# A change to a kernel

A Trainium2 kernel in Tile for eight cores. Each change is traced through the code before it is run; then its result is given, and at the end why.

## The inputs

From the reference program:

~~~python
D_MODEL = 1024
BATCH = 1
SEQ = 256
DEPTH = 1
DEC_BATCH = 1
DEC_SEQ = 1024
PAST_LEN = 128
GLA_HEADS = 4
GLA_DK = 64
GLA_DV = 128
GLA_QK_WIDTH = GLA_HEADS * GLA_DK
GLA_WIDTH = GLA_HEADS * GLA_DV
GLA_GATE_RANK = 16
GLA_GATE_TAU = 16.0
GLA_CHUNK = 64
RWKV_HEAD = 64
RWKV_WIDTH = D_MODEL - GLA_WIDTH
RWKV_HEADS = RWKV_WIDTH // RWKV_HEAD
RWKV_DECAY_RANK = 64
RWKV_AAA_RANK = 64
RWKV_GATE_RANK = 128
RWKV_GN_EPS = 64e-5
MIX_WIDTH = GLA_WIDTH + RWKV_WIDTH
GLA_SPLITS = (GLA_QK_WIDTH, GLA_QK_WIDTH, GLA_WIDTH, GLA_WIDTH, GLA_GATE_RANK, GLA_GATE_RANK)
RWKV_SPLITS = (RWKV_WIDTH, RWKV_WIDTH, RWKV_WIDTH, RWKV_DECAY_RANK, RWKV_DECAY_RANK, RWKV_AAA_RANK, RWKV_GATE_RANK)
GLA_COLS = sum(GLA_SPLITS)
RWKV_COLS = sum(RWKV_SPLITS)
IN_COLS = GLA_COLS + RWKV_COLS
D_FF = 2816
MEM_TOKENS = 256
MEM_HEADS = 4
MEM_HEAD_DIM = D_MODEL // MEM_HEADS
LN_EPS = 1e-5
DEEPNORM_ALPHA = (2.0 * DEPTH) ** 0.25
DEEPNORM_BETA = (8.0 * DEPTH) ** -0.25
~~~

The reference program's inputs, by name, type and shape, before any split over the cores:

~~~text
x_prompt: bfloat16 [1, 256, 1024]
x_sample: bfloat16 [1, 1024, 1024]
mem_prompt: bfloat16 [1, 256, 1024]
mem_sample: bfloat16 [1, 256, 1024]
ffn1_w_in: bfloat16 [1, 1024, 5632]
ffn1_w_out: bfloat16 [1, 2816, 1024]
ln_ffn1_g: bfloat16 [1, 1024]
ln_ffn1_b: bfloat16 [1, 1024]
mix_w_in: bfloat16 [1, 1024, 3424]
gla_gate_up_fwd: bfloat16 [1, 16, 256]
gla_gate_b_fwd: bfloat16 [1, 256]
gla_gate_up_bwd: bfloat16 [1, 16, 256]
gla_gate_b_bwd: bfloat16 [1, 256]
gla_norm_g: bfloat16 [1, 512]
rwkv_mu_prev: bfloat16 [1, 1856]
rwkv_mu_next: bfloat16 [1, 1856]
rwkv_w0_fwd: bfloat16 [1, 512]
rwkv_w_up_fwd: bfloat16 [1, 64, 512]
rwkv_w0_bwd: bfloat16 [1, 512]
rwkv_w_up_bwd: bfloat16 [1, 64, 512]
rwkv_a0: bfloat16 [1, 512]
rwkv_a_up: bfloat16 [1, 64, 512]
rwkv_g_up: bfloat16 [1, 128, 512]
rwkv_k_k: bfloat16 [1, 512]
rwkv_k_a: bfloat16 [1, 512]
rwkv_r_k: bfloat16 [1, 8, 64]
rwkv_lnx_g: bfloat16 [1, 512]
rwkv_lnx_b: bfloat16 [1, 512]
mix_w_out: bfloat16 [1, 1024, 1024]
ln_mix_g: bfloat16 [1, 1024]
ln_mix_b: bfloat16 [1, 1024]
mem_ln_g: bfloat16 [1, 1024]
mem_ln_b: bfloat16 [1, 1024]
ca_w_q: bfloat16 [1, 1024, 1024]
ca_w_kv: bfloat16 [1, 1024, 2048]
ca_w_o: bfloat16 [1, 1024, 1024]
ln_ca_g: bfloat16 [1, 1024]
ln_ca_b: bfloat16 [1, 1024]
ffn2_w_in: bfloat16 [1, 1024, 5632]
ffn2_w_out: bfloat16 [1, 2816, 1024]
ln_ffn2_g: bfloat16 [1, 1024]
ln_ffn2_b: bfloat16 [1, 1024]
~~~

## The kernel

This version passes the check below. Parts that the changes do not touch are left out, as marked.

~~~python
import math
import numpy as np
import ml_dtypes
from concourse import mybir
import concourse.bass as bass
ACT = mybir.ActivationFunctionType
ALU = mybir.AluOpType
BF = mybir.dt.bfloat16
F32 = mybir.dt.float32
HF = mybir.dt.float16
U16 = mybir.dt.uint16
P = 128
GROUPS = [list(range(8))]
ALPHA = 2.0 ** 0.25
NT = 164
NFF = 22
DECAY_SCALE = -math.exp(-0.5)
DUMP = None
def dump(name, ap):
    if DUMP is not None:
        DUMP(name, ap)
def input_shard_spec():
    return {}
def _consts():
    cols, parts, off = {}, [], 0
    def add(name, a):
        nonlocal off
        full = np.zeros((P, a.shape[1]), np.float32)
        full[: a.shape[0]] = a
        cols[name] = (off, a.shape[1])
        parts.append(full)
        off += a.shape[1]
# ... lines 33 to 56 left out
    for l in range(7):
        m = 1 << l
        lo = ((r // (2 * m) == c // (2 * m)) & ((r // m) % 2 == 1) & ((c // m) % 2 == 0)).astype(np.float32)
        add(f"lv{l}_0", lo)
        add(f"lv{l}_1", lo.T)
    return cols, np.concatenate(parts, 1).astype(ml_dtypes.bfloat16)
def kernel(tc, ins, outs):
    nc = tc.nc
    V, S, T, G = nc.vector, nc.scalar, nc.tensor, nc.gpsimd
    ccols, cdata = _consts()
    cdram = nc.inline_tensor(cdata, name="consts_tab")
    pm = np.ones((8, P, 2), np.float32)
    pm[0, :, 0] = 0
    pm[7, :, 1] = 0
    mdram = nc.inline_tensor(pm, name="edge_tab")
    pid = nc.sync.partition_id()
    from contextlib import ExitStack
    es = ExitStack()
    with es:
        pool = es.enter_context(tc.sbuf_pool(name="main", bufs=1))
        wpool = es.enter_context(tc.sbuf_pool(name="wts", bufs=1))
        psp = es.enter_context(tc.psum_pool(name="ps", bufs=1))
        def ps(shape, dt=F32, tag="ps", bufs=6):
            return psp.tile(shape, dt, name="ps_" + tag, tag=tag, bufs=bufs)
        def sb(shape, dt, name, tag=None, bufs=1):
            return pool.tile(shape, dt, name=name, tag=tag or name, bufs=bufs)
        def wtile(shape, name):
            return wpool.tile(shape, BF, name=name, tag="w", bufs=5)
        def mm(out, lhsT, rhs, start=True, stop=True, **kw):
            T.matmul(out, lhsT, rhs, start=start, stop=stop, **kw)
        xs = sb([P, 1024], BF, "xs", tag="sgS")
        xp = sb([36, 1024], BF, "xp", tag="sgP")
        X, XP = ins["x_sample"][0], ins["x_prompt"][0]
        nc.sync.dma_start(out=xs[:], in_=X[bass.ds(pid * 128, 128), :])
        nc.sync.dma_start(out=xp[1:33, :], in_=XP[bass.ds(pid * 32, 32), :])
        nc.sync.dma_start(out=xp[0:1, :], in_=XP[bass.ds((pid * 32 + 255) % 256, 1), :])
        nc.sync.dma_start(out=xp[33:34, :], in_=XP[bass.ds((pid * 32 + 32) % 256, 1), :])
        nc.sync.dma_start(out=xp[34:35, :], in_=X[bass.ds((pid * 128 + 1023) % 1024, 1), :])
        nc.sync.dma_start(out=xp[35:36, :], in_=X[bass.ds((pid * 128 + 128) % 1024, 1), :])
        ct = sb([P, cdata.shape[1]], BF, "consts")
        nc.scalar.dma_start(out=ct[:, 0:P], in_=cdram[:, 0:P])
        nc.scalar.dma_start(out=ct[:, P:], in_=cdram[:, P:])
        def C(name):
            o, n = ccols[name]
            return ct[:, o : o + n]
        edge = sb([P, 2], F32, "edge")
        nc.sync.dma_start(out=edge[:], in_=mdram[bass.ds(pid, 1), :, :].rearrange("o p c -> (o p) c"))
        def ffn_in_load(w, c):
            wt = wtile([P, 8, 2, 256], "win")
            for h in range(2):
                nc.sync.dma_start(
                    out=wt[:, :, h, :],
                    in_=w[:, h * 2816 + c * 256 : h * 2816 + (c + 1) * 256].rearrange("(k p) f -> p k f", p=P),
                )
            return wt
        ident = C("ident")
        identH = sb([P, P], HF, "identH")
        G.tensor_copy(identH[:], ident)
        va = sb([P, P], BF, "va")
        vb = sb([P, P], BF, "vb")
        V.memset(va[:], 0.0)
        V.memset(vb[:], 0.0)
        pcol = {}
        row = [0, 0]
        def vec(which, name, n=None):
            t = (va, vb)[which]
            ap = ins[name][tuple(slice(None) for _ in ins[name].shape)].flatten()
            n = n or ap.shape[0]
            k = n // P
            r0 = row[which]
            G.dma_start(out=t[r0 : r0 + k, :], in_=ap[0 : k * P].rearrange("(r c) -> r c", c=P))
            pcol[name] = (which, r0)
            row[which] += k
        for nme in ["ln_ffn1_g", "ln_ffn1_b", "mem_ln_g", "mem_ln_b", "ln_mix_g", "ln_mix_b", "ln_ca_g", "ln_ca_b",
                    "ln_ffn2_g", "ln_ffn2_b"]:
            vec(0, nme)
        for nme in ["rwkv_mu_prev", "rwkv_mu_next"]:
            ap = ins[nme][tuple(slice(None) for _ in ins[nme].shape)].flatten()
            r0 = row[1]
            G.dma_start(out=vb[r0 : r0 + 13, :], in_=ap[0:1664].rearrange("(r c) -> r c", c=P))
            G.dma_start(out=vb[r0 + 13 : r0 + 14, 0:64], in_=ap[1664:1728].rearrange("(r c) -> r c", c=64))
            G.dma_start(out=vb[r0 + 14 : r0 + 15, :], in_=ap[1728:1856].rearrange("(r c) -> r c", c=P))
            pcol[nme] = (1, r0)
            row[1] += 15
        for nme in ["rwkv_k_k", "rwkv_k_a", "rwkv_a0", "rwkv_r_k", "rwkv_lnx_g", "rwkv_lnx_b", "gla_norm_g"]:
            vec(1, nme)
        pva = sb([P, P], F32, "pva")
        pvb = sb([P, P], F32, "pvb")
        for t, o in ((va, pva), (vb, pvb)):
            pt = ps([P, P], BF)
            T.transpose(pt[:], t[:], ident)
            V.tensor_copy(o[:], pt[:])
        def pv(name, k=0, n=1, rows=slice(0, P)):
            which, r0 = pcol[name]
            return (pva, pvb)[which][rows, r0 + k : r0 + k + n]
        xT = sb([P, 8, NT], BF, "xT", tag="mixT")
        pt = ps([P, 8, P], BF)
        for k in range(8):
            T.transpose(pt[:, k, :], xs[:, k * P : (k + 1) * P], ident)
        V.tensor_copy(xT[:, :, 1:129], pt[:])
        pt = ps([P, 8, 36], BF)
        for k in range(8):
            T.transpose(pt[:, k, :], xp[:, k * P : (k + 1) * P], ident[0:36, 0:36])
        V.tensor_copy(xT[:, :, 130:164], pt[:, :, 0:34])
        V.tensor_copy(xT[:, :, 0:1], pt[:, :, 34:35])
        V.tensor_copy(xT[:, :, 129:130], pt[:, :, 35:36])
        def ffn(w_in, w_out, xin, n, zout):
            hT = sb([P, NFF, NT], HF, "hT")
            for c in range(11):
                wt = ffn_in_load(w_in, c)
                pg = ps([P, 2, n])
                pu = ps([P, 2, n])
                for which, pp in ((0, pg), (1, pu)):
                    for j in range(2):
                        for k in range(8):
                            mm(pp[:, j, :], wt[:, k, which, j * P : (j + 1) * P], xin(k), k == 0, k == 7)
                sg = sb([P, 2, n], HF, "sg", bufs=2)
                S.activation(sg[:], pg[:], ACT.Silu)
                V.tensor_tensor(hT[:, 2 * c : 2 * c + 2, 0:n], sg[:], pu[:], ALU.mult)
            for c in range(4):
                po = ps([P, 2, n])
                for j2 in range(2):
                    wt = wtile([P, NFF, P], "wout")
                    o = c * 256 + j2 * P
                    nc.sync.dma_start(out=wt[:], in_=w_out[:, o : o + P].rearrange("(j p) f -> p j f", p=P))
                    for j in range(NFF):
                        mm(po[:, j2, :], wt[:, j, :], hT[:, j, 0:n], j == 0, j == NFF - 1)
                zout(c, po)
        def layer_norm(z, n, g, b, out, eps):
            sq = sb([P, 8, NT], BF, "lnsq")
            for c in range(4):
                V.tensor_tensor(sq[:, 2 * c : 2 * c + 2, 0:n], z[:, 2 * c : 2 * c + 2, 0:n], z[:, 2 * c : 2 * c + 2, 0:n], ALU.mult)
            s1 = ps([P, n], tag="st", bufs=2)
            s2 = ps([P, n], tag="st", bufs=2)
            for k in range(8):
                mm(s1[:], C("ones1k"), z[:, k, 0:n], k == 0, k == 7)
            for k in range(8):
                mm(s2[:], C("ones1k"), sq[:, k, 0:n], k == 0, k == 7)
            mean = sb([P, NT], HF, "lnmean")
            msq = sb([P, NT], F32, "lnmsq")
            var = sb([P, NT], F32, "lnvar")
            rstd = sb([P, NT], HF, "lnrstd")
            V.tensor_copy(mean[:, 0:n], s1[:])
            S.activation(msq[:, 0:n], s1[:], ACT.Square)
            V.scalar_tensor_tensor(var[:, 0:n], s2[:], float(eps), msq[:, 0:n], ALU.add, ALU.subtract)
            V.tensor_scalar(var[:, 0:n], var[:, 0:n], float(eps), None, ALU.max)
            S.activation(var[:, 0:n], var[:, 0:n], ACT.Ln)
            S.activation(rstd[:, 0:n], var[:, 0:n], ACT.Exp, scale=-0.5)
            tt = sb([P, 8, NT], HF, "lnt", tag="lnsq")
            for c in range(4):
                sl = slice(2 * c, 2 * c + 2)
                V.tensor_tensor(tt[:, sl, 0:n], z[:, sl, 0:n], mean[:, 0:n].unsqueeze(1).broadcast_to([P, 2, n]), ALU.subtract)
                V.tensor_tensor(tt[:, sl, 0:n], tt[:, sl, 0:n], rstd[:, 0:n].unsqueeze(1).broadcast_to([P, 2, n]), ALU.mult)
                for k in range(2 * c, 2 * c + 2):
                    V.tensor_scalar(out(k), tt[:, k, 0:n], pv(g, k), pv(b, k), ALU.mult, ALU.add)
        z1 = sb([P, 8, NT], HF, "z")
        def z_ffn1(c, po):
            V.scalar_tensor_tensor(z1[:, 2 * c : 2 * c + 2, :], po[:], 0.5 / ALPHA, xT[:, 2 * c : 2 * c + 2, :], ALU.mult, ALU.add)
        ffn(ins["ffn1_w_in"][0], ins["ffn1_w_out"][0], lambda k: xT[:, k, :], NT, z_ffn1)
        x1T = sb([P, 8, NT], HF, "x1T")
        layer_norm(z1, NT, "ln_ffn1_g", "ln_ffn1_b", lambda k: x1T[:, k, :], 1e-5 / ALPHA ** 2)
        for col, e in ((0, 0), (130, 0), (129, 1), (163, 1)):
            V.tensor_scalar(x1T[:, :, col], x1T[:, :, col], edge[:, e : e + 1], None, ALU.mult)
        dump("x1T", x1T[:])
        mT = sb([P, 8, 512], HF, "mT", tag="hT")
        for s4 in range(4):
            src = (ins["mem_prompt"], ins["mem_sample"])[s4 // 2][0]
            mt = sb([P, 1024], BF, "memt", bufs=2)
            nc.sync.dma_start(out=mt[:], in_=src[(s4 % 2) * P : (s4 % 2 + 1) * P, :])
            st = sb([P, 2, 6], F32, "memst", bufs=2)
            for hh in range(2):
                V.bn_stats(st[:, hh, :], mt[:, hh * 512 : (hh + 1) * 512])
            ag = sb([P, 2], F32, "memag", bufs=2)
            V.bn_aggr(ag[:], st[:])
            V.tensor_scalar(ag[:, 1:2], ag[:, 1:2], 1e-5, None, ALU.add)
            S.activation(ag[:, 1:2], ag[:, 1:2], ACT.Ln)
            S.activation(ag[:, 1:2], ag[:, 1:2], ACT.Exp, scale=-0.5)
            mn = sb([P, 1024], HF, "memn", tag="la_ab", bufs=2)
            V.tensor_scalar(mn[:], mt[:], ag[:, 0:1], ag[:, 1:2], ALU.subtract, ALU.mult)
            pt = ps([P, 8, P], HF)
            for k in range(8):
                T.transpose(pt[:, k, :], mn[:, k * P : (k + 1) * P], identH)
            for k in range(8):
                V.tensor_scalar(mT[:, k, s4 * P : (s4 + 1) * P], pt[:, k, :], pv("mem_ln_g", k), pv("mem_ln_b", k), ALU.mult, ALU.add)
        wkv = sb([P, 8, 256], BF, "wkv", tag="bkbd")
        for hh in range(2):
            nc.sync.dma_start(
                out=wkv[:, :, hh * P : (hh + 1) * P],
                in_=ins["ca_w_kv"][0][:, bass.ds(hh * 1024 + pid * P, P)].rearrange("(k p) f -> p k f", p=P),
            )
        kvmine = sb([P, 1024], HF, "kvmine", tag="Ps")
        pk = ps([P, 512])
        for k in range(8):
            mm(pk[:], wkv[:, k, 0:P], mT[:, k, :], k == 0, k == 7)
        S.copy(kvmine[:, 0:512], pk[:])
        pk = ps([P, 4, P])
        for t4 in range(4):
            for k in range(8):
                mm(pk[:, t4, :], mT[:, k, t4 * P : (t4 + 1) * P], wkv[:, k, P : 2 * P], k == 0, k == 7)
        S.copy(kvmine[:, 512:1024], pk[:].rearrange("p a b -> p (a b)"))
        def broadcast(dst, src, sems_name, **kw):
            with tc.collective(replica_groups=GROUPS, shared_outs=[dst], sems=1) as cc:
                (recv,) = cc.sems
                inc = cc.remote_dma_broadcast_einops(dst, src, remote_sem=recv, **kw)
                cc.wait_inc(recv, inc, acquire=[dst])
        mw = ins["mix_w_in"][0]
        def wload(src, c0, n):
            wt = wtile([P, 8, 512], "wmix")
            nc.sync.dma_start(out=wt[:, :, 0:n], in_=src[:, c0 : c0 + n].rearrange("(k p) f -> p k f", p=P))
            return wt
        wup = sb([P, 2, 512], BF, "wup")
        G.memset(wup[:], 0.0)
        G.dma_start(out=wup[0:64, 0, :], in_=ins["rwkv_w_up_fwd"][0])
        G.dma_start(out=wup[64:128, 1, :], in_=ins["rwkv_w_up_bwd"][0])
        w0 = sb([P, 2, 512], BF, "w0")
        G.memset(w0[:], 0.0)
        G.dma_start(out=w0[0:1, 0, :], in_=ins["rwkv_w0_fwd"][:, :])
        G.dma_start(out=w0[0:1, 1, :], in_=ins["rwkv_w0_bwd"][:, :])
        gup = sb([32, 2, 256], BF, "gup")
        G.memset(gup[:], 0.0)
        G.dma_start(out=gup[0:16, 0, :], in_=ins["gla_gate_up_fwd"][0])
        G.dma_start(out=gup[16:32, 1, :], in_=ins["gla_gate_up_bwd"][0])
        gb0 = sb([32, 2, 256], BF, "gb0")
        G.memset(gb0[:], 0.0)
        G.dma_start(out=gb0[0:1, 0, :], in_=ins["gla_gate_b_fwd"][:, :])
        G.dma_start(out=gb0[0:1, 1, :], in_=ins["gla_gate_b_bwd"][:, :])
        aup = sb([64, 512], BF, "aup")
        G.dma_start(out=aup[:], in_=ins["rwkv_a_up"][0])
        gateup = sb([P, 512], BF, "gateup")
        G.dma_start(out=gateup[:], in_=ins["rwkv_g_up"][0])
# ... lines 287 to 289 left out
        V.tensor_scalar(cmu[:], cmu[:], -1.0, 1.0, ALU.mult, ALU.add)
        def proj(wt, c0, m):
            pp = ps([m, NT])
            for k in range(8):
                mm(pp[:], wt[:, k, c0 : c0 + m], x1T[:, k, :], k == 0, k == 7)
            return pp
        def shift(pp, m, idx, out):
            psb = sb([P, NT], HF, "sh_p", bufs=3)
            t0 = sb([P, NT], F32, "sh_0", bufs=3)
            S.copy(psb[0:m, :], pp[:])
            S.mul(t0[0:m, :], pp[:], cmu[0:m, idx : idx + 1])
            V.scalar_tensor_tensor(t0[0:m, 1:163], psb[0:m, 0:162], pvb[0:m, mp0 + idx : mp0 + idx + 1], t0[0:m, 1:163], ALU.mult, ALU.add)
            mnx = pvb[0:m, mn0 + idx : mn0 + idx + 1]
            V.scalar_tensor_tensor(out[:, 0:128], psb[0:m, 2:130], mnx, t0[0:m, 1:129], ALU.mult, ALU.add)
            V.scalar_tensor_tensor(out[:, 128:160], psb[0:m, 132:164], mnx, t0[0:m, 131:163], ALU.mult, ALU.add)
        wt = wtile([P, 8, 512], "wmix")
# ... lines 306 to 314 left out
        pp = proj(wt, 0, 32)
# ... lines 316 to 331 left out
        aT = sb([P, 4, 160], HF, "aT")
# ... lines 333 to 337 left out
        for i in range(4):
            pp = ps([P, 160])
            mm(pp[:], gateup[:, i * P : (i + 1) * P], gdT[:])
            V.tensor_copy(gateT[:, i, :], pp[:])
        def rw_block(c0, idx0, name):
            o = sb([P, 4, 160], HF, name)
            wt = wload(mw, 1568 + c0, 512)
            for i in range(4):
                shift(proj(wt, i * P, P), P, idx0 + i, o[:, i, :])
            return o
# ... lines 348 to 351 left out
        wt = wload(mw, 0, 512)
        for i in range(4):
            pp = proj(wt, i * P, P)
            S.mul(qkT[:, i, 0:128], pp[:, 1:129], 0.125 if i < 2 else 1.0)
            S.mul(qkT[:, i, 128:160], pp[:, 131:163], 0.125 if i < 2 else 1.0)
        vgT = sb([P, 4, 160], HF, "vgT")
        wt = wload(mw, 512, 512)
        for i in range(4):
            pp = proj(wt, i * P, P)
            S.copy(vgT[:, i, 0:128], pp[:, 1:129])
            S.copy(vgT[:, i, 128:160], pp[:, 131:163])
        ggn = sb([P, 4, 160], HF, "ggn")
        wt = wload(mw, 1024, 512)
        for i in range(4):
            pp = proj(wt, i * P, P)
            sgm = sb([P, NT], HF, "sgm", bufs=2)
            S.activation(sgm[:], pp[:], ACT.Sigmoid)
            V.scalar_tensor_tensor(ggn[:, i, 0:128], pp[:, 1:129], pv("gla_norm_g", i), sgm[:, 1:129], ALU.mult, ALU.mult)
            V.scalar_tensor_tensor(ggn[:, i, 128:160], pp[:, 131:163], pv("gla_norm_g", i), sgm[:, 131:163], ALU.mult, ALU.mult)
        kkT = sb([P, 4, 160], HF, "kkT")
        kq = sb([P, 4, 160], BF, "kq")
        for i in range(4):
            V.tensor_scalar(kkT[:, i, :], krT[:, i, :], pv("rwkv_k_k", i), None, ALU.mult)
        V.tensor_tensor(kq[:], kkT[:], kkT[:], ALU.mult)
        rn = sb([P, 4, 160], F32, "rn")
        for i in range(0, 4, 2):
            pp = ps([P, 2, 160])
            mm(pp[:], C("blk64"), kq[:, i : i + 2, :])
            V.tensor_scalar(rn[:, i : i + 2, :], pp[:], 1e-24, None, ALU.max)
        rnb = sb([P, 4, 160], F32, "rnb")
        S.activation(rn[:], rn[:], ACT.Ln, scale=2.0 ** 30)
        lnb = sb([P, 1], F32, "lnb")
        V.memset(lnb[:], 15.0 * math.log(2.0))
        S.activation(rnb[:], rn[:], ACT.Exp, scale=-0.5, bias=lnb[:])
        V.tensor_tensor(kkT[:], kkT[:], rnb[:], ALU.mult)
        k2T = sb([P, 4, 160], HF, "k2T")
        for i in range(4):
# ... lines 389 to 408 left out
        for d in range(2):
            for i in range(4):
# ... lines 411 to 416 left out
                E = sb([P, 322], BF, "E", bufs=2)
                E2 = sb([P, 160], BF, "E2", bufs=2)
                S.activation(E[:], pp[:], ACT.Exp, scale=DECAY_SCALE)
                S.activation(E2[:], pp[:, 0:160], ACT.Exp, scale=-DECAY_SCALE)
                V.tensor_tensor(ar[:, d, i, 1, :], rT[:, i, :], E[:, 0:160], ALU.mult)
                V.tensor_tensor(ar[:, d, i, 0, :], kkT[:, i, :], E[:, 160:320], ALU.mult)
                V.tensor_tensor(bt[:, d, i, :], nbT[:, i, :], E2[:], ALU.mult)
                V.tensor_tensor(kt[:, d, i, :], k2T[:, i, :], E2[:], ALU.mult)
                V.tensor_copy(rho[:, d, i, :], E[:, 320:322])
        sc = sb([P, 20, 4, P], HF, "sc")
        Tm = sb([P, 20, P], HF, "Tm")
        TT = sb([P, 20, P], HF, "TT")
        G.tensor_copy(Tm[:], ident.unsqueeze(1).broadcast_to([P, 20, P]))
        G.tensor_copy(TT[:], ident.unsqueeze(1).broadcast_to([P, 20, P]))
        def lvmask(l, d, n):
            return C(f"lv{l}_{d}").bitcast(U16).unsqueeze(1).broadcast_to([P, n, P])
        def evac_scores(u, d, pp):
            V.tensor_tensor(sc[:, u, :, :].rearrange("p a b -> p (a b)"), pp[:], C(f"smask{d}"), ALU.mult)
            V.copy_predicated(TT[:, u, :], C(f"lv0_{1 - d}").bitcast(U16), pp[:, 0:P])
        for d in range(2):
            for h in range(8):
                i, hp = h // 2, h % 2
                hs = slice(hp * 64, hp * 64 + 64)
                pp = ps([P, 512])
                pv4 = pp[:].rearrange("p (x y c) -> p x y c", x=2, y=2)
# ... lines 442 to 454 left out
        Bt = sb([P, 20, P], BF, "Bt")
        bk = sb([P, 2, 16, 64], BF, "bk")
        vtok = sb([P, 8, 64], HF, "vtok")
        vpu = sb([P, 2, 64], HF, "vpu")
        bkbd = sb([P, 2, 4, 4, 64], BF, "bkbd")
# ... lines 460 to 470 left out
        pt = ps([P, 4, P], HF)
# ... lines 472 to 474 left out
        pt = ps([P, 6, P], BF)
# ... lines 476 to 484 left out
        for d in range(2):
            V.tensor_copy(Bt[:, 16 + 2 * d : 18 + 2 * d, 0:64], pt[:, d * 3, :].rearrange("p (a b) -> p a b", a=2))
            for i in range(4):
                qs = slice(i * 32, i * 32 + 32)
                V.tensor_copy(bkbd[qs, :, 2 * d : 2 * d + 2, i, :], pt[qs, d * 3 + 1 : d * 3 + 3, :].rearrange("p q (a b) -> p q a b", a=2))
        def vunit(u):
            return vtok[:, u % 8, :] if u < 16 else vpu[:, u % 2, :]
        for g0 in range(0, 20, 8):
            n = min(8, 20 - g0)
            pp = ps([P, 8, 64])
            for u in range(g0, g0 + n):
                mm(pp[:, u - g0, :], sc[:, u, 1, :], vunit(u))
            S.copy(Bt[:, g0 : g0 + n, 64:128], pp[:, 0:n, :])
        Xb = sb([P, 20, P], HF, "Xb")
        groups = [(0, 4, 0), (8, 4, 1), (4, 4, 0), (12, 4, 1), (16, 2, 0), (18, 2, 1)]
        for l in range(7):
            for u0, n, d in groups:
                if u0 >= 16 and l >= 5:
                    continue
                px = ps([P, n, P])
                for u in range(u0, u0 + n):
                    mm(px[:, u - u0, :], sc[:, u, 0, :], Tm[:, u, :])
                if l == 0:
                    V.copy_predicated(Tm[:, u0 : u0 + n, :], lvmask(0, d, n), px[:])
                    continue
                S.copy(Xb[:, u0 : u0 + n, :], px[:])
                if l < 6 and not (u0 >= 16 and l == 4):
                    pa = ps([P, n, P])
                    for u in range(u0, u0 + n):
                        mm(pa[:, u - u0, :], TT[:, u, :], Xb[:, u, :])
                    V.copy_predicated(Tm[:, u0 : u0 + n, :], lvmask(l, d, n), pa[:])
                pb = ps([P, n, P])
                for u in range(u0, u0 + n):
                    mm(pb[:, u - u0, :], Xb[:, u, :], TT[:, u, :])
                V.copy_predicated(TT[:, u0 : u0 + n, :], lvmask(l, 1 - d, n), pb[:])
        WU = sb([P, 20, P], BF, "WU")
        for u0, n, d in groups:
            pp = ps([P, n, P])
            for u in range(u0, u0 + n):
                mm(pp[:, u - u0, :], TT[:, u, :], Bt[:, u, :])
            S.copy(WU[:, u0 : u0 + n, :], pp[:])
        laS = sb([P, 2, 256], HF, "laS")
        laP = sb([P, 2, 256], HF, "laP")
        G.memset(laP[:], 0.0)
        for src_, n, out_ in ((ggT[:, 0:128], 128, laS), (ggT[:, 128:160], 32, laP)):
            pp = ps([n, 2, 256])
            for d in range(2):
                mm(pp[:, d, :], src_, gup[:, d, :], True, False)
                mm(pp[:, d, :], C("row0")[0:32, 0:n], gb0[:, d, :], False, True)
            ab = sb([P, 2, 256], F32, "la_ab", bufs=2)
            S.activation(ab[0:n], pp[:], ACT.Abs)
            S.activation(ab[0:n], ab[0:n], ACT.Exp, scale=-1.0)
# ... lines 537 to 541 left out
        for d in range(2):
            for i in range(2):
# ... lines 544 to 548 left out
                E = sb([P, 162], BF, "Eg", bufs=2)
# ... lines 550 to 559 left out
        for hp in range(2):
# ... lines 561 to 573 left out
            for d in range(2):
                V.copy_predicated(gap_[:, hp, d, :], C(f"gpm{d}")[0:64, :].bitcast(U16), pp[:, d, :])
        kgt = sb([P, 2, 4, 64], BF, "kgt")
        vgt = sb([P, 4, P], HF, "vgt")
        pt = ps([P, 4, P], BF)
        pth = ps([P, 4, P], HF)
        for d in range(2):
            for i in range(2):
                T.transpose(pt[:, d * 2 + i, :], ktg[:, d, i, 0:128], ident)
        for i in range(4):
            T.transpose(pth[:, i, :], vgT[:, i, 0:128], identH)
        S.copy(kgt[:].rearrange("p a b c -> p (a b c)"), pt[:, 0:4, :].rearrange("p a b -> p (a b)"))
        S.copy(vgt[:], pth[:])
        kgb = sb([64, 2, 2, 2, 64], BF, "kgb")
        vgp = sb([64, 2, P], HF, "vgp")
        G.memset(kgb[:], 0.0)
        pt = ps([64, 2, P], BF)
        pth = ps([64, 2, P], HF)
        for i in range(2):
            qs = slice(i * 32, i * 32 + 32)
            for d in range(2):
                T.transpose(pt[qs, d, :], ktg[:, d, i, 128:160], ident)
            for hp in range(2):
                T.transpose(pth[qs, hp, :], vgT[:, 2 * i + hp, 128:160], identH)
        for i in range(2):
            qs = slice(i * 32, i * 32 + 32)
            V.tensor_copy(kgb[qs, :, :, i, :], pt[qs, 0:2, :].rearrange("p d (a b) -> p d a b", a=2))
        V.tensor_copy(vgp[:], pth[:])
        FS = 388
        send1 = sb([P, 8, FS], BF, "send1", tag="Tm")
        recv1 = sb([P, 8, FS], BF, "recv1", tag="TT")
        G.memset(send1[:, :, 387:388], 0.0)
        rid = sb([P, 8, 64], BF, "rid")
        for hp in range(2):
            G.tensor_copy(rid[hp * 64 : hp * 64 + 64, :, :], ident[hp * 64 : hp * 64 + 64, hp * 64 : hp * 64 + 64].unsqueeze(1).broadcast_to([64, 8, 64]))
        for sq_ in range(2):
            pm_ = ps([P, 8, 64])
            mm(pm_[:].rearrange("p a b -> p (a b)"), ident, rid[:].rearrange("p a b -> p (a b)"), True, True)
            pg_ = ps([P, 8, 64])
            for d in range(2):
                ds_ = slice(d * 64, d * 64 + 64)
                for h in range(8):
                    i, hp = h // 2, h % 2
                    u = d * 8 + h if sq_ == 0 else 16 + d * 2 + hp
                    btk = bk[:, 0, u, :] if sq_ == 0 else bkbd[:, 0, d * 2 + hp, i, :]
                    ktk = bk[:, 1, u, :] if sq_ == 0 else bkbd[:, 1, d * 2 + hp, i, :]
                    mm(pm_[ds_, h, :], WU[:, u, 0:64], btk, False, True, skip_group_check=True)
                    mm(pg_[ds_, h, :], btk, WU[:, u, 64:128], True, False)
                    mm(pg_[ds_, h, :], ktk, vunit(u), False, True)
# ... lines 623 to 648 left out
        QT = sb([P, 8, 160], BF, "QT", tag="Bt")
# ... lines 650 to 659 left out
        pp = ps([P, 2, 4, 32])
# ... lines 661 to 708 left out
        py = ps([P, 4, P])
# ... lines 710 to 731 left out
        po = ps([P, 4, P])
        pop = ps([P, 4, 32])
        for h in range(4):
            i, hp = h // 2, h % 2
            for d in range(2):
                mm(po[:, h, :], vgt[:, h, :], ga[:, hp, d, i, :], d == 0, False)
            mm(po[:, h, :], recv2[:, h * 2, 128:256], qsh[:, h, 0:128], False, True)
        for hp in range(2):
            for d in range(2):
                mm(pop[:].rearrange("p (i q) t -> p q i t", q=2)[:, hp], vgp[:, hp, :], gap_[:, hp, d, :].rearrange("p (a b) -> p a b", a=2), hp == 0 and d == 0, True, skip_group_check=True)
        for h in range(4):
            mm(pop[:, h, :], recv2[:, h * 2 + 1, 128:256], qsh[:, h, 128:160], False, True, skip_group_check=True)
        oT = sb([P, 4, 160], HF, "oT", tag="kkT")
        oq = sb([P, 4, 160], BF, "oq", tag="kq")
        S.copy(oT[:, :, 0:128], po[:])
        S.copy(oT[:, :, 128:160], pop[:])
        V.tensor_tensor(oq[:], oT[:], oT[:], ALU.mult)
        kvall = sb([P, 8, 1024], HF, "kvall", tag="sc")
        broadcast(kvall[:], kvmine[:], "kv", repeat="R p f -> S p R f")
        mixT = sb([P, 8, 160], HF, "mixT")
        lr = sb([P, 4, 160], F32, "lr", tag="rn")
        lrb = sb([P, 4, 160], HF, "lrb", tag="nbT")
        eps_t = sb([P, 2], F32, "eps_t")
        V.memset(eps_t[:, 0:1], 1e-5)
        V.memset(eps_t[:, 1:2], 64e-5)
# ... lines 757 to 784 left out
        dump("mixT", mixT[:])
        def square_proj(w, src, evac):
            for c in range(2):
                wt = wload(w, c * 512, 512)
                for j2 in range(2):
                    pp = ps([P, 2, 160])
                    for j in range(2):
                        for k in range(8):
                            mm(pp[:, j, :], wt[:, k, (j2 * 2 + j) * P : (j2 * 2 + j + 1) * P], src[:, k, :], k == 0, k == 7)
                    evac(c * 4 + j2 * 2, pp)
        z2 = sb([P, 8, NT], HF, "z")
        def z_mix(k0, pp):
            V.scalar_tensor_tensor(z2[:, k0 : k0 + 2, 0:128], pp[:, :, 0:128], 1.0 / ALPHA, x1T[:, k0 : k0 + 2, 1:129], ALU.mult, ALU.add)
            V.scalar_tensor_tensor(z2[:, k0 : k0 + 2, 128:160], pp[:, :, 128:160], 1.0 / ALPHA, x1T[:, k0 : k0 + 2, 131:163], ALU.mult, ALU.add)
# ... lines 799 to 804 left out
        Ps = sb([P, 4, 256], HF, "Ps")
# ... lines 806 to 830 left out
        PT = sb([P, 4, 2, 160], HF, "PT", tag="ar")
# ... lines 832 to 836 left out
        pt = ps([P, 2, P], HF)
# ... lines 838 to 851 left out
        z3 = sb([P, 8, NT], HF, "z")
        def z_ca(k0, pp):
            V.scalar_tensor_tensor(z3[:, k0 : k0 + 2, 0:160], pp[:], 1.0 / ALPHA, x2T[:, k0 : k0 + 2, :], ALU.mult, ALU.add)
        square_proj(ins["ca_w_o"][0], oaT, z_ca)
# ... lines 856 to 858 left out
        z4 = sb([P, 8, NT], HF, "z")
        def z_ffn2(c, po):
            V.scalar_tensor_tensor(z4[:, 2 * c : 2 * c + 2, 0:160], po[:], 0.5 / ALPHA, x3T[:, 2 * c : 2 * c + 2, :], ALU.mult, ALU.add)
        ffn(ins["ffn2_w_in"][0], ins["ffn2_w_out"][0], lambda k: x3T[:, k, :], 160, z_ffn2)
# ... lines 863 to 866 left out
        pt = ps([P, 8, P], HF)
        for k in range(8):
            T.transpose(pt[:, k, :], x4T[:, k, 0:128], identH)
        S.copy(ys[:], pt[:].rearrange("p a b -> p (a b)"))
        pt = ps([32, 8, P], HF)
        for k in range(8):
            T.transpose(pt[:, k, :], x4T[:, k, 128:160], identH)
        V.tensor_copy(yp[:], pt[:].rearrange("p a b -> p (a b)"))
        ysa = sb([P, 8, 1024], BF, "ysa", tag="sc")
        yph = [wpool.tile([32, 8, 512], BF, name=f"ypa{i}", tag="w", bufs=5) for i in range(2)]
        with tc.collective(replica_groups=GROUPS, shared_outs=[ysa[:], yph[0][:], yph[1][:]], sems=3) as cc:
            i1 = cc.remote_dma_broadcast_einops(ysa[:], ys[:], remote_sem=cc.sems[0], repeat="R p f -> S p R f")
            i2 = [cc.remote_dma_broadcast_einops(yph[i][:], yp[:, i * 512 : i * 512 + 512], remote_sem=cc.sems[1 + i], repeat="R p f -> S p R f") for i in range(2)]
            cc.wait_inc(cc.sems[0], i1, acquire=[ysa[:]])
            for i in range(2):
                cc.wait_inc(cc.sems[1 + i], i2[i], acquire=[yph[i][:]])
        nc.sync.dma_start(out=outs[1][0].rearrange("(r p) f -> p r f", p=P), in_=ysa[:])
        for i in range(2):
            nc.scalar.dma_start(out=outs[0][0][:, i * 512 : i * 512 + 512].rearrange("(r p) f -> p r f", p=32), in_=yph[i][:])
~~~

## The check

Each version is built for the chip and then run in the instruction-level simulator with its race detector on. The run must end, and the outputs must be finite and agree with the reference within bounds. A version can fail by a data race, a semaphore race, a deadlock, NaN or inf, wrong values, a read of memory that it has not written, or a refusal by the build. The simulator fills memory that was never written with NaN and refuses most reads of bytes that still belong to an earlier tile. Tile gives a tile its slot at its first write; tiles of one tag take their slots in the order in which the code first writes them, while other ready work may be reordered; a deadlock over slots is found when the kernel is built.

## Change 1, to the kernel above

~~~diff
--- before.py
+++ after.py
@@ -70,6 +70,7 @@
     pm[7, :, 1] = 0
     mdram = nc.inline_tensor(pm, name="edge_tab")
     pid = nc.sync.partition_id()
+    pida = nc.scalar.partition_id()
     from contextlib import ExitStack
     es = ExitStack()
     with es:
@@ -88,19 +89,19 @@
         xp = sb([36, 1024], BF, "xp", tag="sgP")
         X, XP = ins["x_sample"][0], ins["x_prompt"][0]
         nc.sync.dma_start(out=xs[:], in_=X[bass.ds(pid * 128, 128), :])
-        nc.sync.dma_start(out=xp[1:33, :], in_=XP[bass.ds(pid * 32, 32), :])
-        nc.sync.dma_start(out=xp[0:1, :], in_=XP[bass.ds((pid * 32 + 255) % 256, 1), :])
-        nc.sync.dma_start(out=xp[33:34, :], in_=XP[bass.ds((pid * 32 + 32) % 256, 1), :])
-        nc.sync.dma_start(out=xp[34:35, :], in_=X[bass.ds((pid * 128 + 1023) % 1024, 1), :])
-        nc.sync.dma_start(out=xp[35:36, :], in_=X[bass.ds((pid * 128 + 128) % 1024, 1), :])
         ct = sb([P, cdata.shape[1]], BF, "consts")
         nc.scalar.dma_start(out=ct[:, 0:P], in_=cdram[:, 0:P])
+        nc.scalar.dma_start(out=xp[1:33, :], in_=XP[bass.ds(pida * 32, 32), :])
+        nc.scalar.dma_start(out=xp[0:1, :], in_=XP[bass.ds((pida * 32 + 255) % 256, 1), :])
+        nc.scalar.dma_start(out=xp[33:34, :], in_=XP[bass.ds((pida * 32 + 32) % 256, 1), :])
+        nc.scalar.dma_start(out=xp[34:35, :], in_=X[bass.ds((pida * 128 + 1023) % 1024, 1), :])
+        nc.scalar.dma_start(out=xp[35:36, :], in_=X[bass.ds((pida * 128 + 128) % 1024, 1), :])
         nc.scalar.dma_start(out=ct[:, P:], in_=cdram[:, P:])
         def C(name):
             o, n = ccols[name]
             return ct[:, o : o + n]
         edge = sb([P, 2], F32, "edge")
-        nc.sync.dma_start(out=edge[:], in_=mdram[bass.ds(pid, 1), :, :].rearrange("o p c -> (o p) c"))
+        nc.scalar.dma_start(out=edge[:], in_=mdram[bass.ds(pida, 1), :, :].rearrange("o p c -> (o p) c"))
         def ffn_in_load(w, c):
             wt = wtile([P, 8, 2, 256], "win")
             for h in range(2):
@@ -142,10 +143,6 @@
             vec(1, nme)
         pva = sb([P, P], F32, "pva")
         pvb = sb([P, P], F32, "pvb")
-        for t, o in ((va, pva), (vb, pvb)):
-            pt = ps([P, P], BF)
-            T.transpose(pt[:], t[:], ident)
-            V.tensor_copy(o[:], pt[:])
         def pv(name, k=0, n=1, rows=slice(0, P)):
             which, r0 = pcol[name]
             return (pva, pvb)[which][rows, r0 + k : r0 + k + n]
@@ -160,9 +157,11 @@
         V.tensor_copy(xT[:, :, 130:164], pt[:, :, 0:34])
         V.tensor_copy(xT[:, :, 0:1], pt[:, :, 34:35])
         V.tensor_copy(xT[:, :, 129:130], pt[:, :, 35:36])
-        def ffn(w_in, w_out, xin, n, zout):
+        def ffn(w_in, w_out, xin, n, zout, hooks={}):
             hT = sb([P, NFF, NT], HF, "hT")
             for c in range(11):
+                if c in hooks:
+                    hooks[c]()
                 wt = ffn_in_load(w_in, c)
                 pg = ps([P, 2, n])
                 pu = ps([P, 2, n])
@@ -175,12 +174,14 @@
                 V.tensor_tensor(hT[:, 2 * c : 2 * c + 2, 0:n], sg[:], pu[:], ALU.mult)
             for c in range(4):
                 po = ps([P, 2, n])
+                wts = []
+                for hh in range(2):
+                    wt = wtile([P, 11, 256], "wout")
+                    nc.sync.dma_start(out=wt[:], in_=w_out[hh * 1408 : hh * 1408 + 1408, c * 256 : c * 256 + 256].rearrange("(j p) f -> p j f", p=P))
+                    wts.append(wt)
                 for j2 in range(2):
-                    wt = wtile([P, NFF, P], "wout")
-                    o = c * 256 + j2 * P
-                    nc.sync.dma_start(out=wt[:], in_=w_out[:, o : o + P].rearrange("(j p) f -> p j f", p=P))
                     for j in range(NFF):
-                        mm(po[:, j2, :], wt[:, j, :], hT[:, j, 0:n], j == 0, j == NFF - 1)
+                        mm(po[:, j2, :], wts[j // 11][:, j % 11, j2 * P : (j2 + 1) * P], hT[:, j, 0:n], j == 0, j == NFF - 1)
                 zout(c, po)
         def layer_norm(z, n, g, b, out, eps):
             sq = sb([P, 8, NT], BF, "lnsq")
@@ -209,20 +210,26 @@
                 V.tensor_tensor(tt[:, sl, 0:n], tt[:, sl, 0:n], rstd[:, 0:n].unsqueeze(1).broadcast_to([P, 2, n]), ALU.mult)
                 for k in range(2 * c, 2 * c + 2):
                     V.tensor_scalar(out(k), tt[:, k, 0:n], pv(g, k), pv(b, k), ALU.mult, ALU.add)
-        z1 = sb([P, 8, NT], HF, "z")
-        def z_ffn1(c, po):
-            V.scalar_tensor_tensor(z1[:, 2 * c : 2 * c + 2, :], po[:], 0.5 / ALPHA, xT[:, 2 * c : 2 * c + 2, :], ALU.mult, ALU.add)
-        ffn(ins["ffn1_w_in"][0], ins["ffn1_w_out"][0], lambda k: xT[:, k, :], NT, z_ffn1)
-        x1T = sb([P, 8, NT], HF, "x1T")
-        layer_norm(z1, NT, "ln_ffn1_g", "ln_ffn1_b", lambda k: x1T[:, k, :], 1e-5 / ALPHA ** 2)
-        for col, e in ((0, 0), (130, 0), (129, 1), (163, 1)):
-            V.tensor_scalar(x1T[:, :, col], x1T[:, :, col], edge[:, e : e + 1], None, ALU.mult)
-        dump("x1T", x1T[:])
-        mT = sb([P, 8, 512], HF, "mT", tag="hT")
-        for s4 in range(4):
-            src = (ins["mem_prompt"], ins["mem_sample"])[s4 // 2][0]
-            mt = sb([P, 1024], BF, "memt", bufs=2)
-            nc.sync.dma_start(out=mt[:], in_=src[(s4 % 2) * P : (s4 % 2 + 1) * P, :])
+        mT = sb([P, 8, 512], HF, "mT", tag="sc")
+        wkv = sb([P, 8, 256], BF, "wkv", tag="bkbd")
+        kvmine = sb([P, 1024], HF, "kvmine", tag="Ps")
+        memt = [sb([P, 1024], BF, f"memt{i}", tag=("Tm", "TT", "Xb", "Bt")[i]) for i in range(4)]
+        def mem_load():
+            for s4 in range(4):
+                src = (ins["mem_prompt"], ins["mem_sample"])[s4 // 2][0]
+                nc.sync.dma_start(out=memt[s4][:], in_=src[(s4 % 2) * P : (s4 % 2 + 1) * P, :])
+            for hh in range(2):
+                nc.sync.dma_start(
+                    out=wkv[:, :, hh * P : (hh + 1) * P],
+                    in_=ins["ca_w_kv"][0][:, bass.ds(hh * 1024 + pid * P, P)].rearrange("(k p) f -> p k f", p=P),
+                )
+        def params():
+            for t, o in ((va, pva), (vb, pvb)):
+                pt = ps([P, P], BF)
+                T.transpose(pt[:], t[:], ident)
+                V.tensor_copy(o[:], pt[:])
+        def mem_norm(s4):
+            mt = memt[s4]
             st = sb([P, 2, 6], F32, "memst", bufs=2)
             for hh in range(2):
                 V.bn_stats(st[:, hh, :], mt[:, hh * 512 : (hh + 1) * 512])
@@ -231,29 +238,35 @@
             V.tensor_scalar(ag[:, 1:2], ag[:, 1:2], 1e-5, None, ALU.add)
             S.activation(ag[:, 1:2], ag[:, 1:2], ACT.Ln)
             S.activation(ag[:, 1:2], ag[:, 1:2], ACT.Exp, scale=-0.5)
-            mn = sb([P, 1024], HF, "memn", tag="la_ab", bufs=2)
+            mn = sb([P, 1024], HF, "memn", tag=("WU", "bk")[s4 % 2])
             V.tensor_scalar(mn[:], mt[:], ag[:, 0:1], ag[:, 1:2], ALU.subtract, ALU.mult)
             pt = ps([P, 8, P], HF)
             for k in range(8):
-                T.transpose(pt[:, k, :], mn[:, k * P : (k + 1) * P], identH)
+                T.transpose(pt[:, k, :], mn[:, k * P : (k + 1) * P], identH[:])
             for k in range(8):
                 V.tensor_scalar(mT[:, k, s4 * P : (s4 + 1) * P], pt[:, k, :], pv("mem_ln_g", k), pv("mem_ln_b", k), ALU.mult, ALU.add)
-        wkv = sb([P, 8, 256], BF, "wkv", tag="bkbd")
-        for hh in range(2):
-            nc.sync.dma_start(
-                out=wkv[:, :, hh * P : (hh + 1) * P],
-                in_=ins["ca_w_kv"][0][:, bass.ds(hh * 1024 + pid * P, P)].rearrange("(k p) f -> p k f", p=P),
-            )
-        kvmine = sb([P, 1024], HF, "kvmine", tag="Ps")
-        pk = ps([P, 512])
-        for k in range(8):
-            mm(pk[:], wkv[:, k, 0:P], mT[:, k, :], k == 0, k == 7)
-        S.copy(kvmine[:, 0:512], pk[:])
-        pk = ps([P, 4, P])
-        for t4 in range(4):
+        def mem_kv():
+            pk = ps([P, 512])
             for k in range(8):
-                mm(pk[:, t4, :], mT[:, k, t4 * P : (t4 + 1) * P], wkv[:, k, P : 2 * P], k == 0, k == 7)
-        S.copy(kvmine[:, 512:1024], pk[:].rearrange("p a b -> p (a b)"))
+                mm(pk[:], wkv[:, k, 0:P], mT[:, k, :], k == 0, k == 7)
+            S.copy(kvmine[:, 0:512], pk[:])
+            pk = ps([P, 4, P])
+            for t4 in range(4):
+                for k in range(8):
+                    mm(pk[:, t4, :], mT[:, k, t4 * P : (t4 + 1) * P], wkv[:, k, P : 2 * P], k == 0, k == 7)
+            S.copy(kvmine[:, 512:1024], pk[:].rearrange("p a b -> p (a b)"))
+        hooks1 = {3: mem_load, 5: params, 10: mem_kv}
+        for s4 in range(4):
+            hooks1[6 + s4] = lambda s4=s4: mem_norm(s4)
+        z1 = sb([P, 8, NT], HF, "z")
+        def z_ffn1(c, po):
+            V.scalar_tensor_tensor(z1[:, 2 * c : 2 * c + 2, :], po[:], 0.5 / ALPHA, xT[:, 2 * c : 2 * c + 2, :], ALU.mult, ALU.add)
+        ffn(ins["ffn1_w_in"][0], ins["ffn1_w_out"][0], lambda k: xT[:, k, :], NT, z_ffn1, hooks1)
+        x1T = sb([P, 8, NT], HF, "x1T")
+        layer_norm(z1, NT, "ln_ffn1_g", "ln_ffn1_b", lambda k: x1T[:, k, :], 1e-5 / ALPHA ** 2)
+        for col, e in ((0, 0), (130, 0), (129, 1), (163, 1)):
+            V.tensor_scalar(x1T[:, :, col], x1T[:, :, col], edge[:, e : e + 1], None, ALU.mult)
+        dump("x1T", x1T[:])
         def broadcast(dst, src, sems_name, **kw):
             with tc.collective(replica_groups=GROUPS, shared_outs=[dst], sems=1) as cc:
                 (recv,) = cc.sems
@@ -368,6 +381,8 @@
             S.activation(sgm[:], pp[:], ACT.Sigmoid)
             V.scalar_tensor_tensor(ggn[:, i, 0:128], pp[:, 1:129], pv("gla_norm_g", i), sgm[:, 1:129], ALU.mult, ALU.mult)
             V.scalar_tensor_tensor(ggn[:, i, 128:160], pp[:, 131:163], pv("gla_norm_g", i), sgm[:, 131:163], ALU.mult, ALU.mult)
+        kvall = sb([P, 8, 1024], HF, "kvall", tag="hT")
+        broadcast(kvall[:], kvmine[:], "kv", repeat="R p f -> S p R f")
         kkT = sb([P, 4, 160], HF, "kkT")
         kq = sb([P, 4, 160], BF, "kq")
         for i in range(4):
@@ -430,9 +445,20 @@
         G.tensor_copy(TT[:], ident.unsqueeze(1).broadcast_to([P, 20, P]))
         def lvmask(l, d, n):
             return C(f"lv{l}_{d}").bitcast(U16).unsqueeze(1).broadcast_to([P, n, P])
+        def half(ap, l, par):
+            return ap.rearrange("p u (b q m) -> p u b q m", q=2, m=1 << l)[:, :, :, par, :]
+        def lvh(l, d, par, n):
+            v = C(f"lv{l}_{d}").bitcast(U16).rearrange("p (b q m) -> p b q m", q=2, m=1 << l)[:, :, par, :]
+            return v.unsqueeze(1).broadcast_to([P, n, 64 >> l, 1 << l])
         def evac_scores(u, d, pp):
-            V.tensor_tensor(sc[:, u, :, :].rearrange("p a b -> p (a b)"), pp[:], C(f"smask{d}"), ALU.mult)
-            V.copy_predicated(TT[:, u, :], C(f"lv0_{1 - d}").bitcast(U16), pp[:, 0:P])
+            dst = sc[:, u, :, :].rearrange("p a b -> p (a b)")
+            V.copy_predicated(half(TT[:, u : u + 1, :], 0, 1 - d), lvh(0, 1 - d, 1 - d, 1), half(pp[:, 0:P].unsqueeze(1), 0, 1 - d))
+            if u % 2 == 0:
+                V.tensor_tensor(dst, pp[:], C(f"smask{d}"), ALU.mult)
+            else:
+                raw = sb([P, 512], F32, "scr", tag="la_ab", bufs=2)
+                S.copy(raw[:], pp[:])
+                G.tensor_tensor(dst, raw[:], C(f"smask{d}"), ALU.mult)
         for d in range(2):
             for h in range(8):
                 i, hp = h // 2, h % 2
@@ -496,27 +522,41 @@
                 mm(pp[:, u - g0, :], sc[:, u, 1, :], vunit(u))
             S.copy(Bt[:, g0 : g0 + n, 64:128], pp[:, 0:n, :])
         Xb = sb([P, 20, P], HF, "Xb")
+        G.memset(Xb[:], 0.0)
+        tgroups = [[(0, 8, 0)], [(8, 8, 1)], [(16, 2, 0), (18, 2, 1)]]
+        for l in range(7):
+            for parts in tgroups:
+                if parts[0][0] >= 16 and l >= 5:
+                    continue
+                last = l == 6 or (parts[0][0] >= 16 and l == 4)
+                nn = sum(p_[1] for p_ in parts)
+                u00 = parts[0][0]
+                def tview(t):
+                    return t[:].rearrange("p u (b m) -> p u b m", m=1 << l)
+                px = ps([P, nn, 64])
+                for u0, n, d in parts:
+                    for u in range(u0, u0 + n):
+                        mm(px[:, u - u00, :], sc[:, u, 0, :], half(Tm[:, u : u + 1, :], l, d)[:, 0])
+                if l == 0:
+                    for u0, n, d in parts:
+                        V.copy_predicated(half(Tm[:, u0 : u0 + n, :], l, d), lvh(l, d, d, n), tview(px)[:, u0 - u00 : u0 - u00 + n])
+                    continue
+                for u0, n, d in parts:
+                    S.copy(half(Xb[:, u0 : u0 + n, :], l, d), tview(px)[:, u0 - u00 : u0 - u00 + n])
+                if not last:
+                    pa = ps([P, nn, 64])
+                    for u0, n, d in parts:
+                        for u in range(u0, u0 + n):
+                            mm(pa[:, u - u00, :], TT[:, u, :], half(Xb[:, u : u + 1, :], l, d)[:, 0])
+                pb = ps([P, nn, 64])
+                for u0, n, d in parts:
+                    for u in range(u0, u0 + n):
+                        mm(pb[:, u - u00, :], Xb[:, u, :], half(TT[:, u : u + 1, :], l, 1 - d)[:, 0])
+                for u0, n, d in parts:
+                    if not last:
+                        V.copy_predicated(half(Tm[:, u0 : u0 + n, :], l, d), lvh(l, d, d, n), tview(pa)[:, u0 - u00 : u0 - u00 + n])
+                    V.copy_predicated(half(TT[:, u0 : u0 + n, :], l, 1 - d), lvh(l, 1 - d, 1 - d, n), tview(pb)[:, u0 - u00 : u0 - u00 + n])
         groups = [(0, 4, 0), (8, 4, 1), (4, 4, 0), (12, 4, 1), (16, 2, 0), (18, 2, 1)]
-        for l in range(7):
-            for u0, n, d in groups:
-                if u0 >= 16 and l >= 5:
-                    continue
-                px = ps([P, n, P])
-                for u in range(u0, u0 + n):
-                    mm(px[:, u - u0, :], sc[:, u, 0, :], Tm[:, u, :])
-                if l == 0:
-                    V.copy_predicated(Tm[:, u0 : u0 + n, :], lvmask(0, d, n), px[:])
-                    continue
-                S.copy(Xb[:, u0 : u0 + n, :], px[:])
-                if l < 6 and not (u0 >= 16 and l == 4):
-                    pa = ps([P, n, P])
-                    for u in range(u0, u0 + n):
-                        mm(pa[:, u - u0, :], TT[:, u, :], Xb[:, u, :])
-                    V.copy_predicated(Tm[:, u0 : u0 + n, :], lvmask(l, d, n), pa[:])
-                pb = ps([P, n, P])
-                for u in range(u0, u0 + n):
-                    mm(pb[:, u - u0, :], Xb[:, u, :], TT[:, u, :])
-                V.copy_predicated(TT[:, u0 : u0 + n, :], lvmask(l, 1 - d, n), pb[:])
         WU = sb([P, 20, P], BF, "WU")
         for u0, n, d in groups:
             pp = ps([P, n, P])
@@ -584,7 +624,7 @@
             T.transpose(pth[:, i, :], vgT[:, i, 0:128], identH)
         S.copy(kgt[:].rearrange("p a b c -> p (a b c)"), pt[:, 0:4, :].rearrange("p a b -> p (a b)"))
         S.copy(vgt[:], pth[:])
-        kgb = sb([64, 2, 2, 2, 64], BF, "kgb")
+        kgb = sb([64, 2, 2, 2, 64], BF, "kgb", tag="kkT")
         vgp = sb([64, 2, P], HF, "vgp")
         G.memset(kgb[:], 0.0)
         pt = ps([64, 2, P], BF)
@@ -603,7 +643,7 @@
         send1 = sb([P, 8, FS], BF, "send1", tag="Tm")
         recv1 = sb([P, 8, FS], BF, "recv1", tag="TT")
         G.memset(send1[:, :, 387:388], 0.0)
-        rid = sb([P, 8, 64], BF, "rid")
+        rid = sb([P, 8, 64], BF, "rid", tag="aT")
         for hp in range(2):
             G.tensor_copy(rid[hp * 64 : hp * 64 + 64, :, :], ident[hp * 64 : hp * 64 + 64, hp * 64 : hp * 64 + 64].unsqueeze(1).broadcast_to([64, 8, 64]))
         for sq_ in range(2):
@@ -746,8 +786,6 @@
         S.copy(oT[:, :, 0:128], po[:])
         S.copy(oT[:, :, 128:160], pop[:])
         V.tensor_tensor(oq[:], oT[:], oT[:], ALU.mult)
-        kvall = sb([P, 8, 1024], HF, "kvall", tag="sc")
-        broadcast(kvall[:], kvmine[:], "kv", repeat="R p f -> S p R f")
         mixT = sb([P, 8, 160], HF, "mixT")
         lr = sb([P, 4, 160], F32, "lr", tag="rn")
         lrb = sb([P, 4, 160], HF, "lrb", tag="nbT")
@@ -880,6 +918,7 @@
             cc.wait_inc(cc.sems[0], i1, acquire=[ysa[:]])
             for i in range(2):
                 cc.wait_inc(cc.sems[1 + i], i2[i], acquire=[yph[i][:]])
-        nc.sync.dma_start(out=outs[1][0].rearrange("(r p) f -> p r f", p=P), in_=ysa[:])
-        for i in range(2):
-            nc.scalar.dma_start(out=outs[0][0][:, i * 512 : i * 512 + 512].rearrange("(r p) f -> p r f", p=32), in_=yph[i][:])
+        with tc.If(pid == 0):
+            nc.sync.dma_start(out=outs[1][0].rearrange("(r p) f -> p r f", p=P), in_=ysa[:])
+            for i in range(2):
+                nc.sync.dma_start(out=outs[0][0][:, i * 512 : i * 512 + 512].rearrange("(r p) f -> p r f", p=32), in_=yph[i][:])
~~~

### Trace

1. The hunks, in order.
- `pida` is added on the scalar engine, and five `xp` loads and the `edge` load move to the scalar queue.
- The `pva`/`pvb` transposes move into `params()`.
- `ffn` gains `hooks`. Its `wout` tiles become two of `[P, 11, 256]` per `c`.
- The memory path becomes hooks. `mT` takes tag `sc`, the four `memt` tiles take `Tm`, `TT`, `Xb`, `Bt`, and `memn` takes `WU`/`bk`.
- `kvall` takes tag `hT`, and its broadcast moves up to follow `ggn`.
- `evac_scores` splits its work over V, S and G, with a `scr` tile in `la_ab`.
- The triangular solve works on half the columns. `Xb` is memset.
- `kgb` takes tag `kkT`; `rid` takes tag `aT`.
- The output stores sit in `tc.If(pid == 0)` and are all on sync.

2. Loads. `xp[1:33]`, rows 0, 33, 34 and 35 are all still written, 36 rows in total. The addresses use `pida`, a scalar-engine value, on scalar DMAs; `X[bass.ds(pid * 128, 128)]` and `wkv` stay on sync with `pid`. Each register is thus used on its own engine. `ct[:, 0:P]` comes before them on the queue, and Tile orders the readers by semaphore, so queue completion order does not matter.

3. `wout`. Half `hh` covers rows `hh*1408` to `hh*1408+1408`, and 1408 = 11·128. For j=0 the operand is `wts[0][:,0]`, rows 0–127. For j=11 it is `wts[1][:,0]`, rows 1408–1535 = 11·128 on. For j=21 it is `wts[1][:,10]`, rows 2688–2815. Columns `c*256 + j2*128` match the old `o`. Each tile is 5632 bytes, under the 8192 of `win`, and two are live out of 5 slots. The next `c` needs two more, whose predecessors have plain matmul readers.

4. Hooks: are values read before they are written? The order is c=3 `mem_load`, c=5 `params`, c=6..9 `mem_norm(0..3)`, c=10 `mem_kv`. `mem_norm` reads `pv("mem_ln_g", k)`, written at c=5, and the layer norm reads `pva` after the whole ffn. `lambda s4=s4` binds each value. `mem_kv` reads all 512 columns of `mT`, and the last 128 are written at c=9. `wkv` is loaded at c=3. The second `ffn` call passes no hooks. Nothing is read early.

5. Tag order. `memt[0..3]` are first written at c=3, long before `Tm`, `TT`, `Xb`, `Bt`. Their last reader is the `mn` tensor_scalar at c=6..9. `mn` for s4=0 and 2 share the one `WU` slot: the third write waits for eight transposes that are already issued and depend on nothing later. `mT` frees `sc` after `mem_kv`. `kvmine` holds `Ps` until the broadcast, which still comes before the later `Ps`. No cycle appears here.

6. `kvall` in `hT`. The sequence of first writes is ffn1 `hT`, `kvall`, ffn2 `hT`. Can a peer write into `hT` that this core still reads? The destination is declared in `shared_outs=[dst]`, and the collective's ready signals tell the senders when the receiver may be written. `kvmine` is complete before the source is read, by Tile's dependency. The attention readers of `kvall` come before ffn2. Every core issues the collectives in the same new order, so no core waits for one that its peers placed elsewhere.

7. `kgb` in `kkT`: 2·2·2·64·2 = 1024 bytes against 1280. The printed readers of `kkT` (`ar`, the squares and the multiply by `rnb`) come earlier, and `oT` comes after. `rid` is 1024 bytes in `aT`'s 1280. Any later reader of `kkT` or `aT` would lie in left-out lines; no printed line has one.

8. Space. `hT` grows from 8192 to 16384 bytes (8·1024·2). The old `memt` (2·2048), `kgb` (1024) and `rid` (1024) are removed as separate slots. `scr` is 512·4 = 2048, equal to `ab` in `la_ab`. The net growth is 8192−4096−2048 = 2048 bytes. The total cannot be formed, since many tiles are in left-out lines.

9. `evac_scores`. For odd `u`, ScalarE copies PSUM to `raw`, and `G.tensor_tensor` reads `raw` and the mask, both in SBUF. The Trainium skill's PSUM page bars GpSimd from PSUM, and this instruction has no PSUM operand. `raw` has 2 slots and frees when G has read it. `dst` is 512 wide, as before. Each `sc[:, u]` is still written wholly, by one engine.

10. Parities. `lv{l}_0` is `lo`: within one block of `2 * m` rows and columns, ones where `(r//m)%2 == 1` and `(c//m)%2 == 0`. So its columns have parity 0, and those of `lo.T` have parity 1: mask d lives in columns of parity d. `Tm` is updated with `lvh(l, d, d, n)` on `half(..., l, d)`, and `TT` with `1 - d` throughout. At l=0, m=1, `half` gives 64 blocks of one column with step 2; at l=3, 8 blocks of 8; at l=6, one block of 64. Every masked column lies in the selected half, so no update is dropped.

11. Stale `Xb`. At level l only columns of parity d are copied: `S.copy(half(Xb[:, u0 : u0 + n, :], l, d), ...)`. The other columns hold zeros or an earlier level's values, yet `pb` takes all of `Xb[:, u, :]` as its stationary operand. Do stale values reach `TT`? A column of `Xb` becomes a row of `pb`. For d=0 the mask is `lo.T`, with rows of parity 0, which are exactly the fresh columns. For d=1 the mask is `lo`, with rows of parity 1, fresh again. Rows from stale columns are masked away. `G.memset(Xb[:], 0.0)` stops a read of unwritten bytes or of an earlier tile's bytes at l=1. `pa` uses only the fresh half.

12. Order within a level. The old code updated `Tm` before issuing `pb`, which reads only `Xb` and `TT`; the new order leaves those operands alike. `pa` uses `TT` before its update, as before. With `last` true, `pa` is neither made nor read. Units 16–19 stop after l=4, the same as the old condition. The new groups give 0–7 d=0, 8–15 d=1, 16–17 d=0, 18–19 d=1, in agreement with `u = d * 8 + h`.

13. PSUM and operand forms. `px` is 8·64·4 = 2048 bytes, one bank. Each start clears the bank's bits but not its data, and no sum there continues, so the eight single matmuls are safe under the PSUM rule of the Trainium skill. Three tiles of the 6 slots are live per group. The patterns have at most three free dimensions (u, b, m). The rhs is `[P, b, m]` against a `[P, 64]` output, equal in count at 64; whether the builder compares shapes is not shown.

14. Output. Only sync DMAs stand in `tc.If(pid == 0)`, and `pid` is a sync value; the two scalar stores moved accordingly. Core 0 holds all of `ysa` and both `yph` after `wait_inc`, so it writes both outputs completely. Cores 1–7 write nothing. Whether the check reads their copies is not on the page; if it did, unwritten memory would be found there. No wait depends on the removed stores.

15. Weighing. No printed line yields a certain fault. The riskiest new access is the full `Xb` read in `pb`; the memset and the row parity of `lvh(l, 1 - d, 1 - d, n)` close it. What remains open is the core-0-only store, the 2048 added bytes and the matmul operand shapes. The forecast is a pass, with moderate confidence.

Verdict before the run: it passes the check (chance of passing: 69 in 100).

### Result

The version passed the check.

## Why change 1 passed

A near version produced NaN or inf:

~~~text
concourse.bass_interp.WorkerFailure: Worker process crashed during simulation: 2 (exit code 1)
Worker 2 raised bass_rust.NonfiniteError: scr_1730 has 4533 nonfinite elements, 6.91680908203125%
~~~

From that version to this one:

~~~diff
--- before.py
+++ after.py
@@ -457,5 +457,5 @@
                 V.tensor_tensor(dst, pp[:], C(f"smask{d}"), ALU.mult)
             else:
-                raw = sb([P, 512], HF, "scr", tag="la_ab", bufs=2)
+                raw = sb([P, 512], F32, "scr", tag="la_ab", bufs=2)
                 S.copy(raw[:], pp[:])
                 G.tensor_tensor(dst, raw[:], C(f"smask{d}"), ALU.mult)
~~~

The place that broke in the near version is the staging tile `raw` in `evac_scores`. For odd `u`, `S.copy(raw[:], pp[:])` moves the whole fp32 score bank to SBUF before `G.tensor_tensor(dst, raw[:], C(f"smask{d}"), ALU.mult)` masks it; GpSimd cannot read PSUM, so some copy is needed.

The entries copied are unmasked. For even `u` the multiply by the mask reads PSUM directly, so an entry the mask sets to zero never has to fit in half precision. With `raw` in `HF` the scores are rounded to fp16 first, and those beyond its finite range become inf. That is what the message reports, since the dtype of `raw` is all that differs between the failing and the passing version: `scr_1730 has 4533 nonfinite elements, 6.91680908203125%`, and 4533 is that share of 128·512 = 65536. The range plausibly comes from the factors: `E2` is `ACT.Exp` with `scale=-DECAY_SCALE`, a positive scale, held in `BF`, so `bt` and `kt` can grow large where its input is positive; that input and the score matmuls are in left-out lines. Which entries overflowed is not printed.

The line that prevents this is `raw = sb([P, 512], F32, "scr", tag="la_ab", bufs=2)`: the values stay fp32 until the mask has been applied, and only then go to the `HF` tile `sc`. The same number of bytes as `ab` fits the slot, 2048 each.

On a chip. No chip run of this version is shown, and a pass in the simulator leaves that open.

The trace in hindsight. The forecast was right, but no step tested the range of `raw`. Step 9 decided that part on GpSimd's operands, slots and width only, so the real risk stayed unseen; step 15 named `Xb` instead, which closes soundly. Step 8 counts correctly: the `hT` tile itself is 22·164·2 = 7216 bytes, but the old `mT` shared its tag and set the slot to 8192, so `kvall` adds 8192, and less 6144 that leaves 2048. Steps 6 and 7 partly rested on left-out readers. The pass settles the three open doubts of step 15: the core-0 store, the space and the matmul operand shapes.

To carry over. When unmasked PSUM scores are staged through SBUF before their mask is applied, check that the staging dtype holds the range of the entries the mask would remove, not just the kept ones.
